# A change to a kernel

A Trainium2 kernel in raw Bass. Each change is traced through the code before it is run; then its result is given, and at the end why.

## The inputs

From the reference program:

~~~python
D_MODEL = 1024
BATCH = 1
SEQ = 2048
DEPTH = 2
GRID_W = 64
CTX_LEN = 256
D_MIX = 1024
FOUR_GROUPS = 4
FOUR_DIM = 64
D_FOUR = FOUR_GROUPS * FOUR_DIM
NA_HEADS = 6
NA_HEAD_DIM = 64
D_NA = NA_HEADS * NA_HEAD_DIM
NA_KH = 8
NA_KW = 16
GLA_HEADS = 4
GLA_DK = 48
GLA_DV = 96
D_GLA_K = GLA_HEADS * GLA_DK
D_GLA_V = GLA_HEADS * GLA_DV
GLA_RANK = 16
GLA_TAU = 16.0
GLA_CHUNK = 64
ROPE_BASE = 10000.0
EPS = 1e-6
IN_SIZES = (D_FOUR, D_FOUR, D_NA, D_NA, D_NA, D_NA, D_GLA_K, D_GLA_K, D_GLA_V, D_GLA_V, GLA_RANK, GLA_RANK)
D_IN = sum(IN_SIZES)
IN_SPLITS = tuple(int(s) for s in np.cumsum(IN_SIZES)[:-1])
_first_inputs = first_inputs
_narrow_inputs = first_inputs
DEPTH_2 = 1
N_HEADS = 8
HEAD_DIM = 64
ATTN_WIDTH = N_HEADS * HEAD_DIM
DILATIONS = ((128, 1), (512, 4), (2048, 16))
BLK = 128
ROPE_THETA = 10000.0
GMLP_GROUPS = 4
GMLP_WIDTH = D_MODEL // 2
GMLP_GROUP_DIM = GMLP_WIDTH // GMLP_GROUPS
CHUNK = 128
IN_COLS = 4 * ATTN_WIDTH + 3 * GMLP_WIDTH
def setup_inputs(seed=0):
    out = dict(first_inputs(seed))
    for name, value in second_inputs(seed + 1).items():
        if name != "x":
            out[name + "_2"] = value
    return out
def setup_inputs(seed=0):
    import zlib
    import numpy as np
    out = dict(_drawn_inputs(seed))
    spreads = {}
    factors = {'ctx': 3.016,
     'q_norm_2': 8.0,
     'k_norm_2': 8.0,
     'ln_v_g_2': 5.587,
     'ln_v_b_2': 6.109,
     'b_spatial_2': 2.918,
     'g_ple_2': 2.861,
     'b_ple_gate_2': 2.991}
    for name, (base, spread) in spreads.items():
        noise = np.random.default_rng([zlib.crc32(name.encode()), seed]).standard_normal(out[name].shape)
        drawn = base * np.exp(spread * noise) if base else spread * noise
        out[name] = __import__('jax').numpy.asarray(drawn.astype(out[name].dtype))
    for name, factor in factors.items():
        out[name] = (out[name] * factor).astype(out[name].dtype)
    return out
~~~

## The kernel

This version passes the check below. Parts that the changes do not touch are left out, as marked.

~~~python
import math
import numpy as np
import concourse.bass as bass
from concourse import mybir
from contextlib import contextmanager
F32 = mybir.dt.float32
F32R = mybir.dt.float32r
I32 = mybir.dt.int32
ALU = mybir.AluOpType
ACT = mybir.ActivationFunctionType
AX = mybir.AxisListType
D = 1024
KC = D // 128
LX, LC = 2048, 256
LT = LX + LC
NT = LT // 128
# ... lines 17 to 19 left out
D_FOUR, D_NA, D_GK, D_GV = 256, 384, 192, 384
NA_H, NA_D = 6, 64
GRID = 64
ROWS = LX // GRID
KH, KW = 8, 16
GH, GDK, GDV, RANK, CH = 4, 48, 96, 16, 64
NCH = LT // CH
CM = 12
TM = 1024 + D_NA + D_GV
# ... lines 29 to 35 left out
class Phase:
    def __init__(self, nc, name):
        self.nc, self.name = nc, name
    def sb(self, name, shape, dt=F32):
        return self.nc.alloc_sbuf_tensor(f"{self.name}_{name}", list(shape), dt)
    def ps(self, name, shape=(128, 512)):
        return self.nc.alloc_psum_tensor(f"{self.name}_{name}", list(shape), F32)
    def sem(self, name):
        return self.nc.alloc_semaphore(f"{self.name}_{name}")
# ... lines 45 to 85 left out
def ada_phase(nc, io, keep, tokens):
    with phase(nc, "ada") as P:
# ... lines 88 to 96 left out
        c_in, b_in, c_ok, rows_ok, cols_ok, mm_ok = [P.sem(s) for s in ("c_in", "b_in", "c_ok", "rows_ok", "cols_ok", "mm_ok")]
# ... lines 98 to 143 left out
                    nc.vector.tensor_tensor(keep["scale"][:, :, s], tp[:, 16 + s:32:2], nw[:, :], ALU.mult)
# ... lines 145 to 149 left out
def decay_sums(io, hh, d):
    flat = io["branch"].rearrange("a t c -> (a t c)")
    return flat[0:4 * 128 * LT].rearrange("(x p t) -> x p t", p=128, t=LT)[2 * hh + d, :, :]
class Rotation:
    def __init__(self, P, nc, io, tables, chunks):
        self.nc, self.io, self.chunks = nc, io, chunks
# ... lines 156 to 179 left out
    def dve(self, dve, n, a, z):
        nc, r = self.nc, self.at[n]
        t = self.bank[r % 2]
        if r == 0:
            dve.wait_ge(self.table_in, 32)
        dve.wait_ge(self.rot_mm, r + 1)
        if n in self.rank:
            dve.wait_ge(self.rank_out[self.rank[n] % 2], 32 * (self.rank[n] // 2 + 1))
        nc.vector.tensor_tensor(z[:, :], z[:, :], self.cs[:, a:a + 512], ALU.mult)
        nc.vector.tensor_tensor(t[:, :], t[:, :], self.sn[:, a:a + 512], ALU.mult)
        dve.drain()
        nc.vector.tensor_tensor(z[:, :], z[:, :], t[:, :], ALU.add).then_inc(self.rot_ok, 1)
class Modulation:
    def __init__(self, P, nc, io, keep, area):
        self.nc, self.io, self.keep = nc, io, keep
# ... lines 195 to 204 left out
        self.bc = P.sb("mbc", [128, 2 * KC])
        self.nw = P.sb("mnw", [128, KC])
        self.sums = P.ps("msums", (128, 1024))
        self.cols, self.rows = self.sums[:, 0:512], self.sums[:, 512:1024]
        self.w_in = [P.sem(f"mw_in{j}") for j in range(3)]
        (self.w_used, self.one_ok, self.b_in, self.col_in, self.acc_ok, self.red_mm, self.row_ok, self.g_out) = [P.sem(n) for n in (
            "mw_used", "mone_ok", "mb_in", "mcol_in", "macc_ok", "mred_mm", "mrow_ok", "mg_out")]
    def pool(self, pool):
        io, D2 = self.io, 2 * D
# ... lines 214 to 276 left out
    def row(self, dve, j):
# ... lines 278 to 285 left out
    def dve(self, dve, n):
        j, p = (n - self.start) // self.period, (n - self.start) % self.period
        if p == 1 and 1 <= j <= self.NG:
            self.row(dve, j - 1)
        if 0 <= j < len(self.chunks) and p >= 1:
            for k in range(3 * p - 3, min(3 * p, KC)):
                self.step(dve, j, k)
    def columns(self, dve):
        nc, bc = self.nc, self.bc
# ... lines 295 to 299 left out
            nc.vector.tensor_tensor(self.keep["scale"][:, :, s], self.cols[:, 16 + s:32:2], bc[:, KC:2 * KC], ALU.add)
        dve.drain()
        for s in range(2):
            nc.vector.scalar_tensor_tensor(self.keep["scale"][:, :, s], self.keep["scale"][:, :, s], 1.0, self.nw[:, :], ALU.add, ALU.mult)
def norm_transpose(P, nc, src, hT, ident, eps, groups, scale_of, shift_of, ahead=None, normed=False):
# ... lines 305 to 318 left out
    rows = lambda g, n: src(g).rearrange("(t p) d -> p t d", p=128)[:, 4 * (g % 4):4 * (g % 4) + n, :]
    with nc.Block() as block:
# ... lines 321 to 336 left out
        def act_evac(act, g):
            n = groups[g]
            for k in range(1, KC, 2):
                act.wait_ge(tp_ok, KC * g + k + 1)
                lo_taken(act, g, k)
                act.activation(tm[k % 4][:, 0:128 * n], tp[k % 4][:, 0:128 * n], ACT.Identity,
                               scale=scale_of(k, g), bias=shift_of(k, g))
# ... lines 344 to 346 left out
        def _(act):
            for g, n in enumerate(groups):
# ... lines 349 to 355 left out
                act.activation(ss[:, g % 2, 4:4 + n], ss[:, g % 2, 0:n], ACT.Sqrt,
                               scale=1.0 / D, bias=eps[:, 0:1]).then_inc(ss_ok, 1)
# ... lines 358 to 412 left out
def norm_project_cm(P, nc, tokens, hT, ident, scale_of, shift_of, normed, ahead, w, dst, ends, area, rotation, mod=None):
# ... lines 414 to 417 left out
    first, last_use = [u[0] for u in used], [u[-1] for u in used]
# ... lines 419 to 434 left out
    with nc.Block() as block:
        @block.sync
        def _(sp):
            def rows(h):
# ... lines 439 to 626 left out
class DecaySums:
    def __init__(self, P, nc, l, io, tiles):
        self.nc, self.l, self.io = nc, l, io
# ... lines 630 to 635 left out
    def place(self, u):
        a = 512 * (u // 4)
        return u // 2 % 2, u % 2, a, min(512, LT - a)
# ... lines 639 to 645 left out
        l, io = self.l, self.io
        self.ranks(sp, 0)
        for hh in range(2):
# ... lines 649 to 651 left out
    def store(self, sp, u):
        hh, d, a, w = self.place(u)
        sp.wait_ge(self.b_ok, u + 1)
        sp.dma_start(decay_sums(self.io, hh, d)[:, a:a + w], self.g[:, 0:w]).then_inc(self.b_out, 16)
# ... lines 656 to 669 left out
    def act(self, act, u):
        hh, d, a, w = self.place(u)
        g, s = self.g[:, 0:w], self.s[:, 0:w]
        act.wait_ge(self.g_mm, u // 4 + 1)
        if u:
            act.wait_ge(self.b_out, 16 * u)
        act.activation(g, self.bank[u % 4][:, 0:w], ACT.Identity, bias=self.ba[:, 2 * d + hh:2 * d + hh + 1]).then_inc(self.g_ev, 1)
        act.drain()
        act.activation(s, g, ACT.Abs)
        act.drain()
        act.activation(s, s, ACT.Exp, scale=-1.0)
        act.drain()
        act.activation(s, s, ACT.Ln, bias=1.0).then_inc(self.ln_ok, 1)
    def dve(self, dve, u):
        hh, d, a, w = self.place(u)
        g, s, nc = self.g[:, 0:w], self.s[:, 0:w], self.nc
        dve.wait_ge(self.ln_ok, u + 1)
        nc.vector.scalar_tensor_tensor(s, g, 0.0, s, ALU.min, ALU.subtract)
        dve.drain()
        if d == 0:
            nc.vector.tensor_tensor_scan(g, self.start[:, 0:w], s, 0.0, ALU.mult, ALU.add).then_inc(self.b_ok, 1)
        else:
            nc.vector.tensor_tensor_scan(g[:, ::-1], self.start[:, 0:w], s[:, ::-1], 0.0, ALU.mult, ALU.add).then_inc(self.b_ok, 1)
    def finished(self, sp):
        sp.wait_ge(self.b_out, 16 * 20)
def project_tm(P, nc, hT, first, w, dst, widths, funcs, tiles, heads=None, spatial=None, decays=None):
# ... lines 696 to 812 left out
class Neighbourhood:
    def __init__(self, P, last):
        self.last = last
# ... lines 816 to 821 left out
        self.q_in, self.k_in, self.pad_ok, self.pad_in, self.pad_out, self.t_in, self.z_ok = [P.sem(s) for s in (
# ... lines 823 to 829 left out
    def load_tokens(self, eng, io):
        eng.dma_start(self.q[:, :, :], io["zcm"][2:5, :, 0:LX if self.last else LT].rearrange("c p t -> p c t")).then_inc(self.q_in, 16)
        eng.dma_start(self.kk[:, :, :], io["zcm"][5:8, :, :].rearrange("c p t -> p c t")).then_inc(self.k_in, 16)
# ... lines 833 to 843 left out
    def scale(self, nc, pool):
        pool.wait_ge(self.z_ok, 1)
        pool.wait_ge(self.q_in, 16)
        for c in range(3):
            nc.gpsimd.tensor_scalar(self.q[:, c, :], self.q[:, c, :], NA_D ** -0.5, None, ALU.mult)
    def bias(self, nc, dve):
# ... lines 850 to 861 left out
def fourier_phase(nc, l, io, keep, na):
    with phase(nc, f"four{l}") as P:
# ... lines 864 to 874 left out
        fx_in, w_in, d1_in, d2_in, w2_mm, w2_ok, ab_mm, ab_dve, ab_act, y_mm, y_ev, o_mm, o_ev = [P.sem(s) for s in (
# ... lines 876 to 884 left out
        with nc.Block() as block:
            @block.sync
            def _(sp):
                sp.dma_start(dch[:, :, :, :], io["dft_ch"]).then_inc(w_in, 16)
                sp.dma_start(wf[:, :, :], io["w_four"][l:l + 1, :, :, :].rearrange("a p k n -> p (a k) n")).then_inc(w_in, 16)
                sp.dma_start(fx[:, :, 0:LF], io["zcm"][0:2, :, 0:LF].rearrange("c p t -> p c t")).then_inc(fx_in, 16)
# ... lines 891 to 921 left out
            def _(pe):
# ... lines 923 to 950 left out
                for n in range(NO):
# ... lines 952 to 964 left out
                    last.then_inc(o_mm, 1)
            @block.vector
            def _(dve):
# ... lines 968 to 974 left out
                for n in range(NO):
                    dve.wait_ge(o_mm, n + 1)
# ... lines 977 to 989 left out
def neighbourhood_phase(nc, l, io, keep, na, pre):
    with phase(nc, f"na{l}") as P:
# ... lines 992 to 1002 left out
        (v_in, s_mm, m_ok, e_ok, ta_mm, tb_mm, ta_ev, tb_ev, pv_mm, ot_ev, back_mm, pz_ok, o_ev) = [P.sem(s) for s in (
            "v_in", "s_mm", "m_ok", "e_ok", "ta_mm", "tb_mm", "ta_ev", "tb_ev", "pv_mm", "ot_ev", "back_mm", "pz_ok", "o_ev")]
# ... lines 1005 to 1010 left out
        for i in range(0 if na.last else LC // 128):
            tiles.append((LX + 128 * i, 0, 0, 0, False))
        units = [(i, h) for i in range(len(tiles)) for h in range(NA_H)]
# ... lines 1014 to 1019 stand in the diff
            out = [(0, j, 128, j * 128, w0 // 2 + j) for j in range(wl // 128)]
            out += [(1, j, 128, wl + j * 128, NX + j) for j in range(2)]
# ... lines 1022 to 1024 left out
        with nc.Block() as block:
            @block.sync
            def _(sp):
                sp.dma_start(v[:, :, :], io["ztm"][:, 1024:1024 + D_NA].rearrange("(t p) c -> p t c", p=128)).then_inc(v_in, 16)
# ... lines 1029 to 1036 left out
            def _(pe):
# ... lines 1038 to 1084 left out
                pe.wait_ge(na.k_in, 16)
                score_pair(0)
                for p in range(NP + 2):
# ... lines 1088 to 1093 left out
                    if p == 1:
                        pe.wait_ge(v_in, 16)
# ... lines 1096 to 1101 left out
            def _(dve):
                def softmax_max(n):
# ... lines 1104 to 1114 left out
                    if nr:
                        bias = t2[:, h, b0:b0 + nr, :].rearrange("p r c -> p (r c)")
# ... lines 1117 to 1130 left out
                def out(i):
                    dve.wait_ge(back_mm, NPT * (i + 1))
                    dve.wait_ge(e_ok, NA_H * (i + 1))
# ... lines 1134 to 1137 left out
                    nc.vector.tensor_tensor(o[i % 2][:, :].rearrange("p (h d) -> p h d", d=64),
                                            ops[:, 0:D_NA].rearrange("p (h d) -> p h d", d=64),
                                            rd[:, i % 2, :, None].to_broadcast([128, NA_H, 64]), ALU.mult).then_inc(o_ev, 1)
# ... lines 1141 to 1146 stand in the diff
                    if n + 2 < NU:
# ... lines 1148 to 1153 stand in the diff
            def _(act):
                def exps(n):
                    i, h = units[n]
# ... lines 1157 to 1161 left out
                    act.activation(s_sb[n % 3][:, 0:w], s_sb[n % 3][:, 0:w], ACT.Exp, scale=-1.0, bias=m[:, 1:2],
# ... lines 1163 to 1166 left out
                        act.wait_ge(back_mm, p - 1)
                    act.activation(ot[p % 2][:, :], otp[:, 0:128], ACT.Copy).then_inc(ot_ev, 1)
                exps(0)
# ... lines 1170 to 1175 stand in the diff
                    if n >= 4:
                        act.wait_ge(pv_mm, n // 2 - 1)
                    ks = key_tiles(units[n][0])
# ... lines 1179 to 1183 left out
def gla_phase(nc, l, io, keep, wo, pre):
    last_layer = l == DEPTH - 1
    NO = NX if last_layer else NT
    LQ = LX if last_layer else LT
    fwd = list(range(LX // CH, NCH)) + list(range(LX // CH))
    order = [fwd, list(range(NCH - 1, LX // CH - 1, -1)) + list(range(LX // CH - 1, -1, -1))]
# ... lines 1190 to 1205 stand in the diff
        o = [P.sb(f"o{j}", [128, 2 * GDV]) for j in range(2)]
        bank = [P.ps(f"bank{n}") for n in range(8)]
        aps = [[bank[2 * j + h] for h in range(2)] for j in range(2)]
# ... lines 1209 to 1212 left out
        batches = [range(s0, min(s0 + UB, NCH - 1)) for s0 in range(0, NCH - 1, UB)]
        NB = len(batches)
        NS = NCH - 1
        tiles = [n for j in range(NX // 2) for n in (NX // 2 - 1 - j, NX // 2 + j)]
        tiles = (list(range(NX, NT)) if NO == NT else []) + tiles
# ... lines 1218 to 1241 stand in the diff
                        sp.wait_ge(m["o_ok"], NO)
                        wo.load(sp, l, io)
                    sp.wait_ge(m["o_ok"], g + 1)
# ... lines 1245 to 1249 left out
            def _(pe):
                def keys_back(hh, d):
                    pe.wait_ge(m["kte_ok"], 2 * hh + d + 1)
                    for g in range(KG):
                        j = KG * d + g
                        if j >= (2 if hh else 4):
                            pe.wait_ge(m["kt_ev"], 2 * KG * hh + j - (1 if hh else 3))
                        elif hh:
                            pe.wait_ge(m["s_ok"], NS)
                        for t in group(g):
                            last = nc.tensor.transpose(back_bank(hh, j)[:, (t - 4 * g) * 128:(t - 4 * g + 1) * 128],
                                                       ke[hh][d][:, t * 128:(t + 1) * 128], keep["ident"][:, :])
                        last.then_inc(m["kt_mm"], 1)
# ... lines 1263 to 1269 stand in the diff
                        pe.wait_ge(m["o_ok"], NO)
                    if i == 4:
                        pe.wait_ge(m["s_ok"], NS * hh + batches[0][-1] + 1)
                    elif i > 4:
                        pe.wait_ge(m["s_ok"], NS * hh + batches[i - 1][-1] + 1)
                    for s in batches[i]:
                        for d in range(2):
                            c = order[d][s]
                            p0 = 64 * (c % 2)
                            for h in range(2):
                                last = nc.tensor.matmul(ups[i][c % 2][64 * h:64 * h + 64, (s - batches[i][0]) * GDV:(s - batches[i][0] + 1) * GDV],
                                                        kt[d][p0:p0 + 64, c // 2, 64 * h:64 * h + 64],
                                                        v[p0:p0 + 64, c // 2, (2 * hh + h) * GDV:(2 * hh + h + 1) * GDV], start=True, stop=True)
                    last.then_inc(m["u_mm"], 1)
                def products(g):
                    hh, n = g // NO, tiles[g % NO]
                    if g % NO < 2:
                        pe.wait_ge(m["s_ok"], NS * hh + batches[1 + g % NO][-1] + 1)
                    if g >= 2:
                        pe.wait_ge(m["a_ok"], g - 1)
# ... lines 1290 to 1297 left out
                    last.then_inc(m["a_mm"], 1)
                def outputs(g):
                    hh, n = g // NO, tiles[g % NO]
                    pe.wait_ge(m["a_ok"], g + 1)
                    pe.wait_ge(m["s_ok"], NS * hh + max(steps_needed(n), batches[3][-1] + 1))
                    if g >= 1:
                        pe.wait_ge(m["o_ok"], g)
# ... lines 1305 to 1308 left out
                    for d in range(2):
                        for x in range(2):
                            for h in range(2):
                                cc = h ^ x
                                c = 2 * n + cc
                                last = nc.tensor.matmul(ops[h][64 * cc:64 * cc + 64, 0:GDV],
                                                        qd[hh][d][64 * h:64 * h + 64, c * 64:(c + 1) * 64],
                                                        S[64 * h:64 * h + 64, d, c, :], start=False, stop=(d == 1),
                                                        skip_group_check=True)
                    last.then_inc(m["o_mm"], 1)
                keys_back(0, 0)
                keys_back(0, 1)
# ... lines 1321 to 1327 stand in the diff
                            products(hh * NO + n + 1)
                        if hh == 0 and n == 6:
                            keys_back(1, 0)
                        elif hh == 0 and n == 8:
                            keys_back(1, 1)
                        outputs(hh * NO + n)
                        if n < 2:
# ... lines 1335 to 1360 stand in the diff
                        for d in range(2):
                            c, nx = order[d][s], order[d][s + 1]
                            nc.vector.scalar_tensor_tensor(S[:, d, nx, :], S[:, d, c, :], eb[:, hh, d, c:c + 1],
                                                           ups[i][c % 2][:, (s - batches[i][0]) * GDV:(s - batches[i][0] + 1) * GDV],
                                                           ALU.mult, ALU.add)
                        dve.drain().then_inc(m["s_ok"], 1)
                def masked(g):
                    dve.wait_ge(m["a_mm"], g + 1)
                    if g >= 2:
                        dve.wait_ge(m["o_mm"], g - 1)
                    for h in range(2):
                        nc.vector.copy_predicated(at[:, h, :, :].rearrange("p a b -> p (a b)"),
                                                  mask[:, :, :].rearrange("p b c -> p (b c)"), aps[g % 2][h][:, 0:2 * CH])
                    dve.drain()
                    for cc in range(2):
                        r = slice(64 * cc, 64 * cc + 64)
# ... lines 1377 to 1390 stand in the diff
                        chain(hh, i)
                    for n in range(NO):
                        masked(hh * NO + n)
# ... lines 1394 to 1408 stand in the diff
                    act.activation(qd[hh][d][:, 0:LQ], qd[hh][d][:, 0:LQ], ACT.Exp, scale=1.0 / 16, bias=ls[:, 0:1]).then_inc(m["exp_q"], 1)
                def keys_out(hh, d):
                    for g in range(KG):
                        j = KG * d + g
                        act.wait_ge(m["kt_mm"], 2 * KG * hh + j + 1)
                        n = len(group(g))
                        act.activation(kt[d][:, 4 * g:4 * g + n, :],
                                       back_bank(hh, j)[:, 0:128 * n].rearrange("p (a b) -> p a b", b=128), ACT.Copy).then_inc(m["kt_ev"], 1)
                def values_out(g):
                    act.wait_ge(m["o_mm"], g + 1)
                    if g >= 2:
                        act.wait_ge(o_out[g % 2], 16 * (g // 2))
# ... lines 1421 to 1432 stand in the diff
                    exp_queries(1, d)
                for n in range(NO):
                    if n == 6:
                        keys_out(1, 0)
                    elif n == 8:
                        keys_out(1, 1)
                    values_out(n)
# ... lines 1440 to 1465 stand in the diff
        for k in range(KC):
            sp.dma_start(self.raw[k], io["w_out"][l:l + 1, k * 128:(k + 1) * 128, :].rearrange("a p n -> p (a n)")).then_inc(self.raw_in[k], 16)
def normed_rows(io, t):
    return io["z2"][t * 128:(t + 1) * 128, D:2 * D] if t < NX else io["z2"][(t - NX) * 128:(t - NX + 1) * 128, 2 * D:3 * D]
def out_phase(nc, l, io, keep, wo):
    NO = NX if l == DEPTH - 1 else NT
# ... lines 1472 to 1476 left out
    with phase(nc, f"out{l}") as P:
# ... lines 1478 to 1505 left out
        with nc.Block() as block:
            @block.sync
            def _(sp):
                for t in range(NO):
                    rows = slice(t * 128, (t + 1) * 128)
# ... lines 1511 to 1513 left out
                    sp.dma_start(mx[t % 2][:, :], io["mix"][rows, :]).then_inc(ld[t % 2], 16)
                    sp.dma_start(gt[t % 2][:, :], io["ztm"][rows, 0:D]).then_inc(ld[t % 2], 16)
# ... lines 1516 to 1519 left out
                    if t == 0:
                        for h in range(GH):
                            sp.dma_start(gw[:, h, :], io["gla_norm_w"][l:l + 1, :].to_broadcast([128, GDV])).then_inc(gw_in, 16)
# ... lines 1523 to 1543 left out
            def _(dve):
                def mixed(t):
# ... lines 1546 to 1553 left out
                    if t == 0:
                        dve.wait_ge(gw_in, 16 * GH)
# ... lines 1556 to 1625 left out
            def _(act):
                def root(t):
                    act.wait_ge(ss_ok, t + 1)
                    act.activation(ss[:, t % 2, 1, :], ss[:, t % 2, 0, :], ACT.Sqrt, scale=1.0 / GDV, bias=keep["eps"][:, 0:1]).then_inc(sr_ok, 1)
                def rms(t):
# ... lines 1631 to 1635 left out
                    act.activation(ns[:, t % 2, 1:2], ns[:, t % 2, 0:1], ACT.Sqrt, scale=1.0 / D, bias=keep["eps"][:, 0:1]).then_inc(rms_ok, 1)
                def squared(t):
# ... lines 1638 to 1640 left out
                    act.activation(nb[:, t % 2, 1:2], nb[:, t % 2, 0:1], ACT.Sqrt, scale=1.0 / D, bias=keep["eps"][:, 0:1]).then_inc(sq_ok, 1)
                def scaled(t):
# ... lines 1643 to 1645 left out
                    act.activation(xn[t % 2][:, :], x[t % NXB][:, :], ACT.Identity, scale=nb[:, t % 2, 1:2]).then_inc(xn_ok, 1)
# ... lines 1647 to 1695 left out
class HeadNormRope:
    def __init__(self, P, nc, io, keep):
        self.nc, self.io, self.keep = nc, io, keep
# ... lines 1699 to 1714 left out
        io = self.io
# ... lines 1716 to 1738 left out
        for w, (turn, add) in enumerate(((0.25, math.pi / 2), (0.0, 0.0))):
# ... lines 1740 to 1759 left out
    def act(self, act, u, bank):
        j = u % 2
        if u >= 2:
            act.wait_ge(self.ss_ok, u - 1)
        act.activation(self.sq[j][:, :, :].rearrange("p h d -> p (h d)"), bank[:, :], ACT.Square).then_inc(self.sq_ok, 1)
        act.wait_ge(self.ss_ok, u + 1)
        act.activation(self.ss[:, j, 1, :], self.ss[:, j, 0, :], ACT.Sqrt, scale=1.0 / HD,
                       bias=self.keep["eps"][:, 0:1]).then_inc(self.sr_ok, 1)
    def dve(self, dve, u, bank, out, bank_read, stored, stores):
        nc, j = self.nc, u % 2
        x, t, w = self.x[j], u % NX, u // NX
        y = out[:, :].rearrange("p (h d) -> p h d", d=HD)
        dve.wait_ge(self.sq_ok, u + 1)
        if u >= 2:
            dve.wait_ge(self.y_pool, u - 1)
        nc.vector.tensor_tensor(x[:, :, :], bank[:, :].rearrange("p (h d) -> p h d", d=HD),
                                self.wqk[:, w, None, :].to_broadcast([128, HB, HD]), ALU.mult).then_inc(bank_read, 1)
        nc.vector.tensor_reduce(self.ss[:, j, 0, :], self.sq[j][:, :, :], AX.X, ALU.add).then_inc(self.ss_ok, 1)
        dve.wait_ge(self.sr_ok, u + 1)
        nc.vector.reciprocal(self.ss[:, j, 1, :], self.ss[:, j, 1, :])
        dve.drain()
        nc.vector.tensor_tensor(x[:, :, :], x[:, :, :], self.ss[:, j, 1, :, None].to_broadcast([128, HB, HD]), ALU.mult)
        dve.drain().then_inc(self.n_ok, 1)
        c = self.sc[:, 0, t, None, :].to_broadcast([128, HB, 32])
        s = self.sc[:, 1, t, None, :].to_broadcast([128, HB, 32])
        nc.vector.tensor_tensor(self.pr[:, 0, :, :], x[:, :, 0:32], c, ALU.mult)
        nc.vector.tensor_tensor(self.pr[:, 1, :, :], x[:, :, 32:64], s, ALU.mult)
        dve.drain()
        dve.wait_ge(stored, stores)
        nc.vector.tensor_tensor(y[:, :, 0:32], self.pr[:, 0, :, :], self.pr[:, 1, :, :], ALU.subtract).then_inc(self.y_dve, 1)
        dve.drain()
# ... lines 1791 to 1805 left out
class SpatialNorm:
    def __init__(self, P, nc, io, keep):
        self.nc, self.io, self.keep = nc, io, keep
# ... lines 1809 to 1815 left out
    def act(self, act, t):
        mv = self.mv[:, t % 2, :]
        act.wait_ge(self.sd_ok, t + 1)
        act.activation(mv[:, 2:3], mv[:, 1:2], ACT.Sqrt, bias=self.keep["eps"][:, 0:1]).then_inc(self.sr_ok, 1)
    def dve(self, dve, t, v, ev, n):
        vec, mv = self.nc.vector, self.mv[:, t % 2, :]
        dve.wait_ge(ev, n)
        if t == 0:
            dve.wait_ge(self.cst_in, 32)
        vec.bn_stats(self.bn[:, :], v[:, :])
        dve.drain()
        vec.bn_aggr(mv[:, 0:2], self.bn[:, :])
        dve.drain().then_inc(self.sd_ok, 1)
        dve.wait_ge(self.sr_ok, t + 1)
        vec.reciprocal(mv[:, 3:4], mv[:, 2:3])
        dve.drain()
        vec.tensor_scalar(v[:, :], v[:, :], mv[:, 0:1], mv[:, 3:4], ALU.subtract, ALU.mult)
        dve.drain()
        vec.tensor_tensor(v[:, :], v[:, :], self.g[:, :], ALU.mult)
        dve.drain()
        vec.tensor_tensor(v[:, :], v[:, :], self.b[:, :], ALU.add).then_inc(self.v_ok, 1)
    def finished(self, sp, t):
        sp.wait_ge(self.v_ok, t + 1)
class FinalWeights:
    def __init__(self, P):
        self.wo = Split(P.sb, "wo", [128, KC, D])
# ... lines 1842 to 1848 left out
        self.rows = P.sb("rows", [128, KC + 2, D])
        self.rows_in = [P.sem(f"rows_in{k}") for k in range(KC + 2)]
        self.ss = P.sb("hss", [128, 2, NX])
    def load_gate(self, sp, io, k):
        src = io["w_ple_gate"][k * 128:(k + 1) * 128, :] if k < KC else io["w_ple_proj"][(k - KC) * 128:(k - KC + 1) * 128, :]
        sp.dma_start(self.rows[:, k, :], src).then_inc(self.rows_in[k], 16)
# ... lines 1855 to 1859 left out
def branch_phase(nc, io, keep, fw):
# ... lines 1861 to 1869 left out
    with phase(nc, "br") as P:
# ... lines 1871 to 1881 left out
        S = [[P.ps(f"S{h}{j}") for j in range(2)] for h in range(2)]
# ... lines 1883 to 1891 left out
        def rows(n):
# ... lines 1893 to 1900 left out
        def queries(h, p, n):
            _, r, c, b = blocks[n]
            return qT[64 * h:64 * h + 64, p, c + r * 128 * b:c + r * (128 * (b + 1) - 1) + 1:r]
        def keys(h, p, n, b0):
# ... lines 1905 to 1907 left out
        with nc.Block() as block:
# ... lines 1909 to 2055 left out
            def _(act):
# ... lines 2057 to 2064 left out
                def exps(s):
# ... lines 2066 to 2068 left out
                    for a in range(2):
                        for h in range(2):
                            c = 512 + 4 * (s % 2) + 2 * a + h
                            last = act.activation(s_sb[s % 2][:, a, h, c0:256], s_sb[s % 2][:, a, h, c0:256], ACT.Exp, scale=-1.0,
                                                  bias=o[n % 3][:, c:c + 1], accum_out=o[n % 3][:, c + 8:c + 9])
# ... lines 2074 to 2093 left out
def mixed_phase(nc, io, keep, fw):
    with phase(nc, "mo") as P:
        wo = fw.wo
# ... lines 2097 to 2109 left out
        (cst_in, wsT_mm, wsT_ok, ed_ok, ex_ok, sg_mm, sg_ev, mx_ok, t_mm, hi_act, t_ev, o_mm, h_ok, sq_ok) = [P.sem(n) for n in (
            "cst_in", "wsT_mm", "wsT_ok", "ed_ok", "ex_ok", "sg_mm", "sg_ev", "mx_ok", "t_mm", "hi_act", "t_ev", "o_mm", "h_ok", "sq_ok")]
# ... lines 2112 to 2116 left out
        rows = lambda t: slice(t * 128, (t + 1) * 128)
        with nc.Block() as block:
            @block.sync
            def _(sp):
                def load(t):
# ... lines 2122 to 2124 left out
                    sp.dma_start(ob[t % 3][:, :, :], io["branch"][:, rows(t), :].rearrange("b p c -> p b c")).then_inc(ldo[t % 3], 16)
# ... lines 2126 to 2136 left out
            def _(pool):
                def load_h(t):
                    if t >= 3:
                        pool.wait_ge(sto[t % 3], 16 * (t // 3))
                    pool.dma_start(h[t % 3][:, :], io["xres"][rows(t), :]).then_inc(ldh[t % 3], 16)
                for t in range(3):
                    load_h(t)
                for t in range(NX):
                    pool.wait_ge(h_ok, t + 1)
                    pool.wait_ge(sq_ok, t + 1)
                    pool.dma_start(io["xres"][rows(t), :], h[t % 3][:, :]).then_inc(sto[t % 3], 16)
# ... lines 2148 to 2152 left out
            def _(pe):
# ... lines 2154 to 2169 left out
                def project(t):
# ... lines 2171 to 2176 left out
                    last.then_inc(o_mm, 1)
# ... lines 2178 to 2192 left out
            def _(dve):
# ... lines 2194 to 2231 left out
                def take(t):
                    dve.wait_ge(t_mm, t + 1)
                    if t >= 2:
                        dve.wait_ge(o_mm, t - 1)
# ... lines 2236 to 2242 left out
                def residual(t):
                    dve.wait_ge(o_mm, t + 1)
# ... lines 2245 to 2264 left out
            def _(act):
                def weights(u):
                    act.wait_ge(ed_ok, u + 1)
                    act.activation(sm[:, 2, :, :], sm[:, 1, :, :], ACT.Exp).then_inc(ex_ok, 1)
                def take(t):
                    act.wait_ge(t_mm, t + 1)
                    if t >= 2:
                        act.wait_ge(o_mm, t - 1)
# ... lines 2273 to 2289 left out
def last_phase(nc, io, keep, fw):
    with phase(nc, "fin") as P:
# ... lines 2292 to 2311 left out
        rows = lambda t: slice(t * 128, (t + 1) * 128)
        part = lambda k, i: (hi(k)[:, i * 512:(i + 1) * 512], lo(k)[:, i * 512:(i + 1) * 512])
        with nc.Block() as block:
            @block.sync
            def _(sp):
                def load(t):
                    if t >= 4:
                        sp.wait_ge(out[t % 4], 16 * (t // 4))
                    sp.dma_start(h[t % 4][:, :], io["xres"][rows(t), :]).then_inc(ldh[t % 4], 16)
                    if t >= 2:
                        sp.wait_ge(p_mm, t - 1)
                    sp.dma_start(pl[t % 2][:, :], io["p2"][rows(t), :]).then_inc(ldp[t % 2], 16)
# ... lines 2324 to 2328 left out
            def _(pool):
                for k in range(1, KC + 2, 2):
                    pool.wait_ge(w_hi, k + 1)
                    nc.gpsimd.tensor_tensor(lo(k), fw.rows[:, k, :], hi(k).bitcast(F32), ALU.subtract).then_inc(w_pool, 1)
                for t in range(NX):
                    pool.wait_ge(out_ok, t + 1)
                    pool.dma_start(io["out"][0, rows(t), :], h[t % 4][:, :]).then_inc(out[t % 4], 16)
# ... lines 2336 to 2374 left out
            def _(dve):
# ... lines 2376 to 2419 left out
                for k in range(0, KC + 2, 2):
                    dve.wait_ge(w_hi, k + 1)
                    vec.tensor_tensor(lo(k), fw.rows[:, k, :], hi(k).bitcast(F32), ALU.subtract).then_inc(w_dve, 1)
# ... lines 2423 to 2432 left out
            def _(act):
# ... lines 2434 to 2445 left out
                def halves(ks):
                    for k in ks:
                        act.wait_ge(fw.rows_in[k], 16)
                        act.activation(hi(k), fw.rows[:, k, :], ACT.Copy).then_inc(w_hi, 1)
                act.activation(fw.ss[:, 1, :], fw.ss[:, 0, :], ACT.Sqrt, scale=1.0 / D, bias=keep["eps"][:, 0:1]).then_inc(rs_ok, 1)
# ... lines 2451 to 2458 left out
def second_block(nc, io, keep):
    with nc.cleanup_on_exit():
# ... lines 2461 to 2470 left out
        with phase(nc, "tw2") as W:
            first = FirstChunk(W, io["w_in2"][order[0], :, :, :], 512)
# ... lines 2473 to 2487 left out
def first_layer(nc, l, io, keep):
    last = l == DEPTH - 1
    xin = (lambda g: io["x"] if g < 4 else io["ctx"]) if l == 0 else (lambda g: io["z2"][0:LX, D:2 * D] if g < 4 else io["z2"][0:LC, 2 * D:3 * D])
    with phase(nc, f"tw{l}") as W:
        first = FirstChunk(W, io["w_gate"][l * 2, :, :, :], 512)
# ... lines 2493 to 2496 left out
        with nc.cleanup_on_exit():
            hT = Split(nc.alloc_sbuf_tensor, f"hT_{l}", [128, KC, LT])
            with phase(nc, f"cm{l}") as P:
                order = [0, 1, 8, 9, 10, 11, 2, 3, 4, 5, 6, 7]
                ends = [LX if last and c in (0, 1, 2, 3, 4, 9) else LT for c in order]
                late = P.sb("area", [128, 3584])
                norm_project_cm(P, nc, tokens, hT, keep["ident"],
                                lambda k, g: keep["scale"][:, k, g // 4:g // 4 + 1],
                                lambda k, g: keep["shift"][:, k, g // 4:g // 4 + 1], l > 0, first.load,
                                lambda c: io["w_cm"][l * CM + order[c], :, :, :], lambda c, a, b: io["zcm"][order[c], :, a:b], ends, [area, late],
                                Rotation(P, nc, io, area, (2, 3, 4, 5)), None if last else Modulation(P, nc, io, keep, late))
            with phase(nc, f"tm{l}") as P:
                tiles = [NX if last else NT] * 2 + [NT] * 2
                project_tm(P, nc, hT, first, lambda c: io["w_gate" if c < 2 else "w_val"][l * 2 + c % 2, :, :, :],
                           lambda c, t: io["ztm"][t * 128:(t + 1) * 128, (c * 512 if c < 2 else 256 + c * 384):(c * 512 + 512 if c < 2 else 640 + c * 384)],
                           [512, 512, 384, 384], [ACT.Silu] * 2 + [ACT.Copy] * 2, tiles, decays=DecaySums(P, nc, l, io, tiles))
    with phase(nc, f"pre{l}") as Q:
        pre = LinearInputs(Q, nc)
# ... lines 2515 to 2521 stand in the diff
            gla_phase(nc, l, io, keep, wo, pre)
            out_phase(nc, l, io, keep, wo)
def program(nc, io):
    keep = {
        "ident": nc.alloc_sbuf_tensor("ident", [128, 128], F32),
        "eps": nc.alloc_sbuf_tensor("eps", [128, 1], F32),
        "cs": nc.alloc_sbuf_tensor("cs", [128, KC, 2], F32),
        "shift": nc.alloc_sbuf_tensor("shift", [128, KC, 2], F32),
        "scale": nc.alloc_sbuf_tensor("scale", [128, KC, 2], F32),
# ... lines 2531 to 2588 left out
def shape_tables():
# ... lines 2590 to 2609 left out
    rows, cols = (pos // GRID).astype(f4), (pos % GRID).astype(f4)
# ... lines 2611 to 2636 left out
    io = {n: nc.dram_tensor(f"in_{n}", v.shape, mybir.dt.from_np(v.dtype), kind="ExternalInput").ap()
          for n, v in arrays.items()}
# ... lines 2639 to 2641 left out
        io[n] = nc.dram_tensor(f"scr_{n}", s, F32, kind="ExternalOutput" if n in debug else "Internal").ap()
# ... lines 2643 to 2652 left out
~~~

## The check

Each version is built for the chip and then run in the instruction-level simulator with its race detector on. The run must end, and the outputs must be finite and agree with the reference within bounds. A version can fail by a data race, a semaphore race, a deadlock, NaN or inf, wrong values, a read of memory that it has not written, or a refusal by the build. The simulator fills memory that was never written with NaN and refuses most reads of bytes that still belong to an earlier tile.

## Change 1, to the kernel above

~~~diff
--- before.py
+++ after.py
@@ -1014,6 +1014,7 @@
         NU = len(units)
         NP = NU // 2
         NPT = NA_H // 2
+        first = 4 * NA_H
         def key_tiles(i):
             _, w0, nr, _, _ = tiles[i]
             wl = nr * GRID
@@ -1141,6 +1142,7 @@
                 for j in range(2):
                     last = nc.vector.memset(pt[j][64:128, :, 6, :], 0.0)
                 last.then_inc(pz_ok, 1)
+                nc.vector.memset(pre.ls[:, :], math.log(GDK ** -0.5)).then_inc(pre.ls_ok, 1)
                 softmax_max(0)
                 softmax_max(1)
                 for n in range(NU + 4):
@@ -1148,6 +1150,8 @@
                         softmax_max(n + 2)
                     if n < NU:
                         probs_out(n)
+                    if 0 <= n - first - 2 < len(pre.pieces):
+                        pre.dve(dve, n - first - 2)
                     if n >= NA_H and (n - 4) % NA_H == NA_H - 1:
                         out((n - 4) // NA_H)
             @block.scalar
@@ -1170,6 +1174,8 @@
                 for n in range(NU):
                     if n + 1 < NU:
                         exps(n + 1)
+                    if 0 <= n - first < len(pre.pieces):
+                        pre.act(act, n - first)
                     if n % 2 and n >= 2:
                         values_out(n // 2 - 1)
                     act.wait_ge(tb_mm, n + 1)
@@ -1190,16 +1196,14 @@
     KG = (NT + 3) // 4
     with phase(nc, f"gla{l}") as P:
         mask = P.sb("mask", [128, 2, CH], I32)
-        ls = P.sb("ls", [128, 1])
-        q = [P.sb(f"q{j}", [128, LT]) for j in range(2)]
-        pre.beside(P)
-        k = [pre.k, P.sb("k1", [128, LT])]
-        v = pre.v
-        qd = [pre.sums, [P.sb(f"qd1{d}", [128, LT]) for d in range(2)]]
-        kd = [wo.buf[2:4], [P.sb(f"kd1{d}", [128, LT]) for d in range(2)]]
+        ls = pre.ls
+        q, k = P.sb("q", [128, LT]), P.sb("k", [128, LT])
+        v = P.sb("v", [128, NT, GH * GDV])
+        qd = [pre.rows[0:2], [P.sb(f"qd1{d}", [128, LT]) for d in range(2)]]
+        kd = [pre.rows[2:4], [P.sb(f"kd1{d}", [128, LT]) for d in range(2)]]
         kt = [P.sb(f"kt{d}", [128, NT, 128]) for d in range(2)]
         ke = [kd[1], [P.sb(f"ke{d}", [128, LT]) for d in range(2)]]
-        eb = P.sb("eb", [128, 2, 2, NCH])
+        eb = pre.eb
         S = P.sb("S", [128, 2, NCH, GDV])
         at = P.sb("at", [128, 2, 2, CH])
         asum = [P.sb(f"asum{j}", [128, 2, 128]) for j in range(2)]
@@ -1218,24 +1222,24 @@
         def steps_needed(n):
             return max(order[0].index(2 * n + 1), order[1].index(2 * n))
         names = ("cst_in",
-                 "ls_ok", "exp_q", "exp_k", "qd_ok", "kte_ok", "kt_mm", "kt_ev", "u_mm", "s_ok", "a_mm", "a_ok", "o_mm", "o_ok")
+                 "exp_q", "exp_k", "qd_ok", "kte_ok", "kt_mm", "kt_ev", "u_mm", "s_ok", "a_mm", "a_ok", "o_mm", "o_ok")
         m = {n: P.sem(n) for n in names}
-        b_in = [pre.sums_in, [P.sem(f"b1{d}_in") for d in range(2)]]
-        q_in, k_in = [P.sem(f"q{hh}_in") for hh in range(2)], [pre.keys_in, P.sem("k1_in")]
+        b_in = [P.sem(f"b{d}_in") for d in range(2)]
+        q_in, k_in, v_in = P.sem("q_in"), P.sem("k_in"), P.sem("v_in")
         o_out = [P.sem(f"o_out{j}") for j in range(2)]
         def group(g):
             return range(4 * g, min(4 * g + 4, NT))
         with nc.Block() as block:
             @block.sync
             def _(sp):
-                sp.dma_start(q[0][:, 0:LQ], io["zcm"][8, :, 0:LQ]).then_inc(q_in[0], 16)
+                sp.dma_start(v[:, :, :], io["ztm"][:, 1024 + D_NA:TM].rearrange("(t p) c -> p t c", p=128)).then_inc(v_in, 16)
                 for cc in range(2):
                     sp.dma_start(mask[64 * cc:64 * cc + 64, :, :],
                                  io["gla_mask"][64 * cc:64 * cc + 64, :, 64 * cc:64 * cc + 64]).then_inc(m["cst_in"], 16)
-                sp.dma_start(qd[1][0][:, :], decay_sums(io, 1, 0)).then_inc(b_in[1][0], 16)
-                sp.dma_start(k[1][:, :], io["zcm"][11, :, :]).then_inc(k_in[1], 16)
-                sp.dma_start(qd[1][1][:, :], decay_sums(io, 1, 1)).then_inc(b_in[1][1], 16)
-                sp.dma_start(q[1][:, 0:LQ], io["zcm"][9, :, 0:LQ]).then_inc(q_in[1], 16)
+                sp.dma_start(qd[1][0][:, :], decay_sums(io, 1, 0)).then_inc(b_in[0], 16)
+                sp.dma_start(k[:, :], io["zcm"][11, :, :]).then_inc(k_in, 16)
+                sp.dma_start(qd[1][1][:, :], decay_sums(io, 1, 1)).then_inc(b_in[1], 16)
+                sp.dma_start(q[:, 0:LQ], io["zcm"][9, :, 0:LQ]).then_inc(q_in, 16)
                 for g in range(2 * NO):
                     hh, n = g // NO, tiles[g % NO]
                     if g == NO:
@@ -1263,7 +1267,7 @@
                 def states(hh, i):
                     if i == 0:
                         pe.wait_ge(m["kt_ev"], KG * 2 * (hh + 1))
-                        pe.wait_ge(pre.values_in, 16)
+                        pe.wait_ge(v_in, 16)
                     if hh and i == 1:
                         pe.wait_ge(m["a_ok"], NO)
                     if hh and i == 3:
@@ -1321,7 +1325,8 @@
                 for hh in range(2):
                     for i in range(5):
                         states(hh, i)
-                    pe.wait_ge(m["qd_ok"], 2 * (hh + 1))
+                    if hh:
+                        pe.wait_ge(m["qd_ok"], 2)
                     products(hh * NO)
                     for n in range(NO):
                         if n + 1 < NO:
@@ -1335,26 +1340,26 @@
                             states(hh, 5 + n)
             @block.vector
             def _(dve):
-                def keys_decayed(hh, d):
-                    dve.wait_ge(m["exp_k"], 2 * hh + d + 1)
-                    dve.wait_ge(k_in[hh], 16)
-                    nc.vector.tensor_tensor(kd[hh][d][:, :], k[hh][:, :], kd[hh][d][:, :], ALU.mult)
+                def keys_decayed(d):
+                    dve.wait_ge(m["exp_k"], d + 1)
+                    dve.wait_ge(k_in, 16)
+                    nc.vector.tensor_tensor(kd[1][d][:, :], k[:, :], kd[1][d][:, :], ALU.mult)
                     dve.drain()
                 def keys_to_end(hh, d):
                     nc.vector.tensor_tensor(ke[hh][d][:, :].rearrange("p (c t) -> p c t", t=CH),
                                             kd[hh][d][:, :].rearrange("p (c t) -> p c t", t=CH),
                                             eb[:, hh, d, :, None].to_broadcast([128, NCH, CH]), ALU.mult).then_inc(m["kte_ok"], 1)
-                def queries_decayed(hh, d):
-                    dve.wait_ge(m["exp_q"], 2 * hh + d + 1)
-                    dve.wait_ge(q_in[hh], 16)
-                    nc.vector.tensor_tensor(qd[hh][d][:, 0:LQ], q[hh][:, 0:LQ], qd[hh][d][:, 0:LQ], ALU.mult).then_inc(m["qd_ok"], 1)
-                def prepare(hh, n):
+                def queries_decayed(d):
+                    dve.wait_ge(m["exp_q"], d + 1)
+                    dve.wait_ge(q_in, 16)
+                    nc.vector.tensor_tensor(qd[1][d][:, 0:LQ], q[:, 0:LQ], qd[1][d][:, 0:LQ], ALU.mult).then_inc(m["qd_ok"], 1)
+                def prepare(n):
                     if n in (0, 2):
-                        keys_decayed(hh, n // 2)
+                        keys_decayed(n // 2)
                     elif n in (1, 3):
-                        keys_to_end(hh, n // 2)
+                        keys_to_end(1, n // 2)
                     elif n in (4, 5):
-                        queries_decayed(hh, n - 4)
+                        queries_decayed(n - 4)
                 def chain(hh, i):
                     dve.wait_ge(m["u_mm"], hh * NB + i + 1)
                     for s in batches[i]:
@@ -1377,14 +1382,14 @@
                         last = nc.vector.tensor_tensor(asum[g % 2][r, :, r], at[r, :, 0, :], at[r, :, 1, :], ALU.add)
                     last.then_inc(m["a_ok"], 1)
                     dve.drain()
-                nc.vector.memset(ls[:, :], math.log(GDK ** -0.5)).then_inc(m["ls_ok"], 1)
+                for d in range(2):
+                    keys_to_end(0, d)
                 nc.vector.memset(at[:, :, :, :], 0.0)
                 for j in range(2):
                     nc.vector.memset(asum[j][:, :, :], 0.0)
                 for d in range(2):
                     nc.vector.memset(S[:, d, order[d][0], :], 0.0)
-                for n in range(6):
-                    prepare(0, n)
+                dve.drain()
                 dve.wait_ge(m["cst_in"], 32)
                 for hh in range(2):
                     for i in range(4):
@@ -1394,15 +1399,14 @@
                         if n < 3:
                             chain(hh, 4 + n)
                         elif hh == 0:
-                            prepare(1, n - 3)
+                            prepare(n - 3)
             @block.scalar
             def _(act):
                 def exp_keys(hh, d):
-                    act.wait_ge(b_in[hh][d], 16)
+                    act.wait_ge(b_in[d], 16)
                     bc = qd[hh][d][:, :].rearrange("p (c t) -> p c t", t=CH)
                     act.activation(eb[:, hh, d, :], bc[:, :, CH - 1] if d == 0 else bc[:, :, 0], ACT.Exp, scale=1.0 / 16)
-                    if hh:
-                        act.wait_ge(m["kt_mm"], KG * (d + 1))
+                    act.wait_ge(m["kt_mm"], KG * (d + 1))
                     act.activation(kd[hh][d][:, :], qd[hh][d][:, :], ACT.Exp, scale=-1.0 / 16).then_inc(m["exp_k"], 1)
                 def exp_queries(hh, d):
                     act.drain()
@@ -1421,12 +1425,7 @@
                     for h in range(2):
                         last = act.activation(o[g % 2][:, h * GDV:(h + 1) * GDV], ops[h][:, 0:GDV], ACT.Copy)
                     last.then_inc(m["o_ok"], 1)
-                act.wait_ge(m["ls_ok"], 1)
-                exp_keys(0, 0)
-                exp_keys(0, 1)
-                exp_queries(0, 0)
                 keys_out(0, 0)
-                exp_queries(0, 1)
                 keys_out(0, 1)
                 for d in range(2):
                     exp_keys(1, d)
@@ -1440,26 +1439,53 @@
                 for n in range(NO):
                     values_out(NO + n)
 class LinearInputs:
+    W = 256
     def __init__(self, P, nc):
+        self.nc = nc
         self.sums_in = [P.sem(f"sums{d}_in") for d in range(2)]
-        self.keys_in, self.values_in = P.sem("keys_in"), P.sem("values_in")
-        self.nc = nc
-    def place(self, P):
-        self.sums = self.behind(P, "sums")
-        self.k, self.v = self.beside(P)
-    def behind(self, P, name):
-        return [self.nc.alloc_sbuf_tensor(f"{P.name}_{name}{d}", [128, LT], F32, side="right") for d in range(2)]
-    def beside(self, P):
-        return (self.nc.alloc_sbuf_tensor(f"{P.name}_k0", [128, LT], F32, side="right"),
-                self.nc.alloc_sbuf_tensor(f"{P.name}_v", [128, NT, GH * GDV], F32, side="right"))
+        self.keys_in, self.queries_in, self.exp_ok, self.ls_ok = P.sem("keys_in"), P.sem("queries_in"), P.sem("exp_ok"), P.sem("ls_ok")
+    def place(self, P, LQ):
+        self.LQ = LQ
+        self.rows, self.eb, self.ls = self.behind(P)
+        self.k, self.q = [self.nc.alloc_sbuf_tensor(f"{P.name}_{n}0", [128, LT], F32, side="right") for n in "kq"]
+        self.pieces = []
+        for d in range(2):
+            self.pieces += [("ends", d, 0)] + [("keys", d, a) for a in range(0, LT, self.W)] + [("queries", d, a) for a in range(0, LQ, self.W)]
+    def behind(self, P):
+        right = lambda n, shape: self.nc.alloc_sbuf_tensor(f"{P.name}_{n}", shape, F32, side="right")
+        return [right(f"row{j}", [128, LT]) for j in range(4)], right("eb", [128, 2, 2, NCH]), right("ls", [128, 1])
     def load(self, sp, io):
-        sp.dma_start(self.sums[0][:, :], decay_sums(io, 0, 0)).then_inc(self.sums_in[0], 16)
+        sp.dma_start(self.rows[0][:, :], decay_sums(io, 0, 0)).then_inc(self.sums_in[0], 16)
         sp.dma_start(self.k[:, :], io["zcm"][10, :, :]).then_inc(self.keys_in, 16)
-        sp.dma_start(self.sums[1][:, :], decay_sums(io, 0, 1)).then_inc(self.sums_in[1], 16)
-        sp.dma_start(self.v[:, :, :], io["ztm"][:, 1024 + D_NA:TM].rearrange("(t p) c -> p t c", p=128)).then_inc(self.values_in, 16)
+        sp.dma_start(self.rows[1][:, :], decay_sums(io, 0, 1)).then_inc(self.sums_in[1], 16)
+        sp.dma_start(self.q[:, 0:self.LQ], io["zcm"][8, :, 0:self.LQ]).then_inc(self.queries_in, 16)
+    def act(self, act, j):
+        what, d, a = self.pieces[j]
+        b, e = self.rows[d], self.rows[2 + d]
+        if what == "ends":
+            act.wait_ge(self.sums_in[d], 16)
+            act.wait_ge(self.ls_ok, 1)
+            bc = b[:, :].rearrange("p (c t) -> p c t", t=CH)
+            act.activation(self.eb[:, 0, d, :], bc[:, :, CH - 1] if d == 0 else bc[:, :, 0], ACT.Exp, scale=1.0 / 16)
+            act.drain().then_inc(self.exp_ok, 1)
+        elif what == "keys":
+            act.activation(e[:, a:a + self.W], b[:, a:a + self.W], ACT.Exp, scale=-1.0 / 16)
+            act.drain().then_inc(self.exp_ok, 1)
+        else:
+            act.activation(b[:, a:a + self.W], b[:, a:a + self.W], ACT.Exp, scale=1.0 / 16, bias=self.ls[:, 0:1]).then_inc(self.exp_ok, 1)
+    def dve(self, dve, j):
+        what, d, a = self.pieces[j]
+        if what == "ends":
+            return
+        if j == 1:
+            dve.wait_ge(self.keys_in, 16)
+            dve.wait_ge(self.queries_in, 16)
+        dve.wait_ge(self.exp_ok, j + 1)
+        x, y = (self.rows[2 + d], self.k) if what == "keys" else (self.rows[d], self.q)
+        self.nc.vector.tensor_tensor(x[:, a:a + self.W], y[:, a:a + self.W], x[:, a:a + self.W], ALU.mult)
 class OutputWeights:
     def __init__(self, P, pre):
-        self.buf = pre.behind(P, "buf") + [P.sb(f"buf{j}", [128, LT]) for j in (2, 3)]
+        self.buf = pre.behind(P)[0]
         self.raw = [self.buf[k // 2][:, (k % 2) * D:(k % 2 + 1) * D] for k in range(KC)]
         self.raw_in = [P.sem(f"raw_in{k}") for k in range(KC)]
     def load(self, sp, l, io):
@@ -2515,7 +2541,7 @@
         with phase(nc, f"nain{l}") as P:
             na = Neighbourhood(P, last)
             fourier_phase(nc, l, io, keep, na)
-            pre.place(P)
+            pre.place(P, LX if last else LT)
             neighbourhood_phase(nc, l, io, keep, na, pre)
         with phase(nc, f"wo{l}") as P:
             wo = OutputWeights(P, pre)
~~~

### Trace

1. Hunks in order.
   - `first = 4 * NA_H` is 24.
   - The neighbourhood DVE block gains a memset of `pre.ls`, which increments `ls_ok`, and `pre.dve` pieces at n-26.
   - The neighbourhood ACT loop gains `pre.act` pieces at n-24.
   - In gla, q and k become single buffers, v is loaded here, and `qd[0]`, `kd[0]`, `eb`, `ls` come from `pre`. `b_in`, `q_in`, `k_in`, `v_in` are reshaped.
   - PE waits `v_in`, and waits `qd_ok` 2 only when hh is 1.
   - DVE and ACT drop the head-pair 0 preparation, and `exp_keys` always waits `kt_mm`.
   - `LinearInputs` gets four rows, eb, ls, k, q and pieces. `OutputWeights.buf` is the four rows. `place` takes LQ.

2. Piece count. LT is 2304, so there are 9 key pieces per d. Queries give 9 pieces, or 8 in the last layer where LQ is 2048. With one "ends" each, the totals are 38 and 36. All slices are full 256 columns: the last starts at 2048 (keys) or 1792 (queries, last layer). NU is 18*6 = 108 or 16*6 = 96. ACT runs the pieces at n = 24..61 and DVE at n = 26..63, so every piece is issued.

3. Does `exp_ok` count correctly? Each ACT branch increments it once: piece 0 gives 1, piece 1 gives 2, piece 37 gives 38. DVE waits `j + 1`. "ends" returns on DVE without a wait, and j = 1 then waits for 2. For d=1 in the first layer, "ends" is j = 19, and j = 20 waits for 21. All increments come from ACT, whose queue the Trainium skill calls strict FIFO, so no other increment can meet the wait.

4. Hazards inside the pieces. "ends" reads `b` and drains. "keys" reads `b`, writes `e` = `rows[2 + d]`, and drains. "queries" overwrites `b` in place only after all nine key pieces have drained, so no raw sum is lost. DVE multiplies the same 256 columns after `exp_ok`; ACT never returns to them in this phase. For d=1 the rows are 1 and 3, disjoint from 0 and 2. `self.k` and `self.q` are covered by the waits at j == 1, which later pieces inherit in DVE program order. `sums_in[d]` guards each row's first ACT read. `ls_ok` guards the bias.

5. Can the interleaving deadlock? ACT at n = 24 has run `exps(25)`, needing `softmax_max(25)`, which DVE issues at n = 23. DVE's piece 0 at n = 26 does nothing. Piece 1 at n = 27 needs ACT's piece at n = 25. To get there ACT needs `tb_mm` 25, for unit 24, whose `probs_out(24)` DVE issued at n = 24, and `exps(26)`, whose maximum came at DVE n = 24. So DVE always waits two units behind its own supply. A middle trip, DVE n = 44 waiting for ACT n = 42, has the same shape. The last trip, 63 waiting for 61, is also before NU.

6. When is `pre.load` issued? ACT blocks at n = 24 on `sums_in[0]`. `out(2)` is at DVE n = 21, and `out(3)` at n = 27 needs the pair that ACT's `values_out(11)` handles at n = 25. A load placed after a wait for the fourth stored tile would deadlock. The SP lines 1029 to 1036 are left out, so its place is not visible; this remains a risk without evidence.

7. Placement. In nain, `place` calls `behind` first (four rows, eb, ls), then k and q, all on the right. In wo, `behind(P)` makes the same sequence again from the right, reserving the same bytes while gla uses the old handles. k and q are not reserved again, and gla reads neither: its `q` and `k` are fresh buffers loaded with `zcm` 9 and 11. The old right side was 2*9216 + 9216 + 27648 = 55296 bytes. The new one is 4*9216 + 576 + 4 + 18432 = 55876, so growth in nain is 580 bytes before padding. The total cannot be formed. gla sheds two LT rows, one of q and one of k.

8. gla DVE start. `keys_to_end(0, d)` reads `kd[0][d]` = `rows[2 + d]`, finished in the earlier block, and `eb[:, 0, d]` from "ends". It writes `ke[0][d]`, which is `kd[1][d]`, and increments `kte_ok` to 1 and 2. PE's `keys_back(0, d)` waits for exactly those. The memsets of at, asum and S are followed by the new `dve.drain()`, in place of drains lost with `prepare(0, n)`.

9. gla ACT. The queue is now `keys_out(0,0)`, `keys_out(0,1)`, then `exp_keys(1, d)`. KG is 5, and `kt_mm` reaches 5 and 10 from head pair 0. `exp_keys(1, d)` waits `KG * (d + 1)` before overwriting `kd[1][d]`, so the transposes have finished. `exp_k` now restarts at 1, matched by `keys_decayed` waiting `d + 1`; `exp_q` likewise. `b_in[d]` has one increment of 16, by the load of `qd[1][d]`. `k_in` and `q_in` have one each.

10. Removed waits. PE lost `qd_ok` 2 before `products(0)`. That wait protected `qd[0]` and `kd[0]`; both are complete before gla starts. For hh = 1, `qd_ok` gets two increments from `prepare(4)` and `prepare(5)` at n = 7 and 8 of head pair 0, and `if hh: wait 2` matches. The bank guards remain: `states(0, 0)` waits `kt_ev` 10, and `products` waits on `s_ok`. The lost `ls_ok` wait covered `ls`, which now comes from a memset in the earlier block.

11. Does `wo.load` overwrite live rows? SP waits `o_ok` NO first. By then all head-pair-0 products and outputs are done, and `keys_to_end(0)` was long before. Head pair 1 uses `qd1`, `kd1`, and `eb`, which lies outside the four rows. `raw` spans columns 0..2047 of each row, inside 2304.

12. v. It is read only by PE, first in `states` after `v_in` 16; later reads follow in program order. The new tensor_tensor operands are SBUF F32 starting at partition 0, so no quadrant mismatch arises.

13. Weighing. No printed line fails. The riskiest new access is the in-place query exponential on `rows[d]`, closed by the `act.drain()` in each key piece and by `exp_ok`. What remains open is the hidden place of `pre.load` and the 580 bytes in nain. The forecast is a pass.

Verdict before the run: it passes the check (chance of passing: 82 in 100).

### Result

The version passed the check. It also gave the right result on a Trainium2 chip.

## Why change 1 passed

A near version failed with a data race:

~~~text
RaceCondition: Single-core race (core 0)
READ(gla0_S) without proper synchronization with prior op WRITE(gla0_S) which is DVE instruction #871, but this READ is only synchronized with DVE instructions through #867.
Prior Instruction I-12054 : DVE Memset out=[dt.float32@gla0_S_set+3072:[[6912, 128], [1, 96]]] mode=Const constant=0 
[cut]
~~~

From that version to this one:

~~~diff
--- before.py
+++ after.py
@@ -1390,4 +1390,5 @@
                 for d in range(2):
                     nc.vector.memset(S[:, d, order[d][0], :], 0.0)
+                dve.drain()
                 dve.wait_ge(m["cst_in"], 32)
                 for hh in range(2):
~~~

The easiest place to break is the start state of the recurrence. DVE writes `nc.vector.memset(S[:, d, order[d][0], :], 0.0)`, and the first `chain(0, 0)` reads those bytes on the same engine as `S[:, d, c, :]`. Before the change, `prepare(0, n)` stood between them, and `keys_decayed` contained `dve.drain()`. The change removes those calls, and its new `dve.drain()` after the memsets replaces them.

The near version differs only by that line. Its message names the memset at offset 3072 as DVE #871. `order[0][0]` is chunk 32, and 32 × 96 = 3072, so this is the d = 0 memset. Counting back over two `asum` memsets and one `at` memset makes #867 likely the second `keys_to_end(0, d)`. That fits the reader's only other ordering: `kte_ok` to PE, then back through `u_mm`. The reader is likely the first `scalar_tensor_tensor`.

The message says that the read is synchronized with DVE only through #867; it does not name the wait, and `u_mm` is read from the code. The Trainium skill's Vector engine page agrees that queue order does not make a same-engine read-after-write safe. It also measured that one intervening DVE op removes the stale read. Here the d = 1 memset intervenes, so harm on a chip without the drain is unclear and not run.

The trace in hindsight. The forecast was right. Step 8 decided it: it saw the memsets "followed by the new `dve.drain()`, in place of drains lost with `prepare(0, n)`". It did not name the reader, the first `chain`, and step 13 ranked the in-place query exponential as riskiest instead. No step states a falsehood. Recounted: 38 and 36 pieces, ACT units 24 to 61, DVE 26 to 63, and 55876 − 55296 = 580 bytes.

Step 6 rested on left-out lines for the place of `pre.load`, and step 7 could not form the space total. The result settles both for this version: the load comes early enough and the build finds space.

To carry over. When work moves out of a Vector block, list each `dve.drain()` that leaves with it, and check that every write before the removed calls is still drained, or covered by a later wait, before the same engine reads it.
